# Start-up initialisation of the low-rank constant tiles (`onesr`, `alr`, `wa`) moved from the constant-loading stream to setup

A Trainium2 kernel in Tile, reviewed for correctness before it was run.

## The reference

~~~python
import math
import jax, jax.numpy as jnp
from jax import lax
import numpy as np
D_MODEL = 1024
BATCH = 1
SEQ = 1024
DEPTH = 1
DEC_BATCH = 8
DEC_SEQ = 1
PAST_LEN = 8192
PAGE_SIZE = 128
GLA_HEADS = 4
GLA_KEY = D_MODEL // 2
GLA_VAL = D_MODEL
GLA_DK = GLA_KEY // GLA_HEADS
GLA_DV = GLA_VAL // GLA_HEADS
GLA_LORA = 16
GLA_TAU = 16.0
GLA_CHUNK = 64
RWKV_HEAD = 64
RWKV_WIDTH = D_MODEL
RWKV_HEADS = RWKV_WIDTH // RWKV_HEAD
RWKV_DECAY_LORA = 64
RWKV_AAA_LORA = 64
RWKV_DECAY_SCALE = 0.606531
GLA_SPLITS = (GLA_KEY, GLA_KEY, GLA_VAL, GLA_VAL, GLA_LORA)
RWKV_SPLITS = (RWKV_WIDTH, RWKV_WIDTH, RWKV_WIDTH, RWKV_WIDTH,
               RWKV_DECAY_LORA, RWKV_AAA_LORA)
GLA_COLS = sum(GLA_SPLITS)
RWKV_COLS = sum(RWKV_SPLITS)
GATE_COLS = 2 * D_MODEL
N_IN = GLA_COLS + RWKV_COLS + GATE_COLS
DEEPNORM_ALPHA = (2.0 * DEPTH) ** 0.25
DEEPNORM_BETA = (8.0 * DEPTH) ** -0.25
LN_EPS = 1e-5
GLA_NORM_EPS = 1e-5
RWKV_GN_EPS = 64e-5
L2_EPS = 1e-12
kernel_name = "gla_rwkv7_gated_hybrid_step"
def _split(x, sizes):
    idx = np.cumsum(np.array(sizes))[:-1].tolist()
    return jnp.split(x, idx, axis=-1)
def _layernorm(x, g, b, eps):
    xf = x.astype(jnp.float32)
    mu = jnp.mean(xf, axis=-1, keepdims=True)
    var = jnp.mean(jnp.square(xf - mu), axis=-1, keepdims=True)
    return ((xf - mu) * lax.rsqrt(var + eps) * g + b).astype(x.dtype)
def _to_chunks(t, C):
    B, T, H, Dd = t.shape
    return t.reshape(B, T // C, C, H, Dd).transpose(1, 0, 3, 2, 4)
def _gla_chunked(q, k, v, log_a, S0):
    B, T = q.shape[0], q.shape[1]
    C = min(GLA_CHUNK, T)
    pad = (-T) % C
    if pad:
        pw = ((0, 0), (0, pad), (0, 0), (0, 0))
        q, k, v, log_a = (jnp.pad(t, pw) for t in (q, k, v, log_a))
    qc, kc, vc, gc = (_to_chunks(t, C) for t in (q, k, v, log_a))
    mask = jnp.tril(jnp.ones((C, C), dtype=bool))[:, :, None]
    def step(S, inp):
        qi, ki, vi, gi = inp
        b = jnp.cumsum(gi, axis=2)
        diff = b[:, :, :, None, :] - b[:, :, None, :, :]
        decay = jnp.exp(jnp.where(mask, diff, -jnp.inf))
        A = jnp.einsum('bhid,bhjd,bhijd->bhij', qi, ki, decay)
        o = jnp.einsum('bhij,bhjv->bhiv', A, vi) + jnp.einsum('bhid,bhdv->bhiv', qi * jnp.exp(b), S)
        b_last = b[:, :, -1:, :]
        S_new = jnp.exp(b_last[:, :, 0, :])[..., None] * S + jnp.einsum(
            'bhjd,bhjv->bhdv', ki * jnp.exp(b_last - b), vi)
        return S_new, o
    S, o = lax.scan(step, S0, (qc, kc, vc, gc))
    n = o.shape[0]
    o = o.transpose(1, 0, 3, 2, 4).reshape(B, n * C, GLA_HEADS, GLA_DV)[:, :T]
    return o, S
def _rwkv7_scan(r, w, k, v, kk, a, S0):
    def step(S, inp):
        rt, wt, kt, vt, kkt, at = inp
        sa = jnp.einsum('bhvk,bhk->bhv', S, -kkt)
        S = S * wt[:, :, None, :] + sa[..., None] * (kkt * at)[:, :, None, :] + vt[..., None] * kt[:, :, None, :]
        y = jnp.einsum('bhvk,bhk->bhv', S, rt)
        return S, y
    xs = tuple(jnp.moveaxis(t, 1, 0) for t in (r, w, k, v, kk, a))
    S, ys = lax.scan(step, S0, xs)
    return jnp.moveaxis(ys, 0, 1), S
def _layer(x, S_gla0, S_rwkv0, shift0, w_in, gla_alpha_w2, gla_alpha_b, gla_norm_w,
           rwkv_mu, rwkv_w0, rwkv_w2, rwkv_a0, rwkv_a2, rwkv_k_k, rwkv_k_a, rwkv_r_k,
           rwkv_lnx_w, rwkv_lnx_b, w_up_gla, w_up_rwkv, w_out, ln_g, ln_b):
    B, T, _ = x.shape
    p = jnp.einsum('btd,dn->btn', x, w_in)
    p_gla, p_rwkv, p_gate = _split(p, (GLA_COLS, RWKV_COLS, GATE_COLS))
    q, k, v, g_a, a_lr = _split(p_gla, GLA_SPLITS)
    log_a = jax.nn.log_sigmoid((jnp.einsum('btr,rk->btk', a_lr, gla_alpha_w2) + gla_alpha_b)
                               .astype(jnp.float32)) / GLA_TAU
    hq = lambda t, d: t.astype(jnp.float32).reshape(B, T, GLA_HEADS, d)
    o_gla, S_gla = _gla_chunked(hq(q, GLA_DK) * (GLA_DK ** -0.5), hq(k, GLA_DK), hq(v, GLA_DV),
                                log_a.reshape(B, T, GLA_HEADS, GLA_DK), S_gla0.astype(jnp.float32))
    o_gla = o_gla * lax.rsqrt(jnp.mean(jnp.square(o_gla), axis=-1, keepdims=True) + GLA_NORM_EPS) * gla_norm_w
    o_gla = o_gla.reshape(B, T, GLA_VAL).astype(x.dtype) * jax.nn.silu(g_a)
    prev = jnp.concatenate([shift0[:, None, :].astype(p_rwkv.dtype), p_rwkv[:, :-1]], axis=1)
    pr = p_rwkv + (prev - p_rwkv) * rwkv_mu
    r, kb, vb, g_b, w_lr, aa_lr = _split(pr, RWKV_SPLITS)
    f32 = lambda t: t.astype(jnp.float32)
    w = jnp.exp(-RWKV_DECAY_SCALE * jax.nn.sigmoid(f32(rwkv_w0 + jnp.einsum('btr,rc->btc', jnp.tanh(w_lr), rwkv_w2))))
    a = jax.nn.sigmoid(f32(rwkv_a0 + jnp.einsum('btr,rc->btc', aa_lr, rwkv_a2)))
    kb = f32(kb)
    hr = lambda t: t.reshape(B, T, RWKV_HEADS, RWKV_HEAD)
    kk = hr(kb * rwkv_k_k)
    kk = kk / jnp.maximum(jnp.sqrt(jnp.sum(jnp.square(kk), axis=-1, keepdims=True)), L2_EPS)
    kb = kb * (1.0 + (a - 1.0) * rwkv_k_a)
    rh, kh, vh = hr(f32(r)), hr(kb), hr(f32(vb))
    y, S_rwkv = _rwkv7_scan(rh, hr(w), kh, vh, kk, hr(a), S_rwkv0.astype(jnp.float32))
    mu = jnp.mean(y, axis=-1, keepdims=True)
    var = jnp.mean(jnp.square(y - mu), axis=-1, keepdims=True)
    y = ((y - mu) * lax.rsqrt(var + RWKV_GN_EPS)).reshape(B, T, RWKV_WIDTH) * rwkv_lnx_w + rwkv_lnx_b
    bonus = jnp.sum(rh * kh * rwkv_r_k, axis=-1, keepdims=True) * vh
    y = y + bonus.reshape(B, T, RWKV_WIDTH)
    o_rwkv = y.astype(x.dtype) * jax.nn.silu(g_b)
    gate_a, gate_b = _split(p_gate, (D_MODEL, D_MODEL))
    m = (jax.nn.sigmoid(gate_a) * jnp.einsum('btc,cd->btd', o_gla, w_up_gla)
         + jax.nn.sigmoid(gate_b) * jnp.einsum('btc,cd->btd', o_rwkv, w_up_rwkv))
    out = jnp.einsum('btd,de->bte', m, w_out)
    y_out = _layernorm(DEEPNORM_ALPHA * x + out, ln_g, ln_b, LN_EPS)
    return y_out, S_gla.astype(S_gla0.dtype), S_rwkv.astype(S_rwkv0.dtype), p_rwkv[:, -1].astype(shift0.dtype)
def setup_inputs(seed: int = 0) -> dict:
    key = jax.random.key(seed)
    ks = jax.random.split(key, 26)
    nrm = lambda k, shape, s: s * jax.random.normal(k, shape, jnp.float32)
    L = DEPTH
    return {
        "x_prompt": nrm(ks[0], (BATCH, SEQ, D_MODEL), 1.0),
        "x_sample": nrm(ks[1], (DEC_BATCH, DEC_SEQ, D_MODEL), 1.0),
        "state_gla": nrm(ks[2], (L, DEC_BATCH, GLA_HEADS, GLA_DK, GLA_DV), 0.5),
        "state_rwkv": nrm(ks[3], (L, DEC_BATCH, RWKV_HEADS, RWKV_HEAD, RWKV_HEAD), 0.3),
        "state_rwkv_shift": nrm(ks[4], (L, DEC_BATCH, RWKV_COLS), 1.0),
        "w_in": nrm(ks[5], (L, D_MODEL, N_IN), D_MODEL ** -0.5),
        "gla_alpha_w2": nrm(ks[6], (L, GLA_LORA, GLA_KEY), GLA_LORA ** -0.5),
        "gla_alpha_b": nrm(ks[7], (L, GLA_KEY), 0.5),
        "gla_norm_w": 1.0 + nrm(ks[8], (L, GLA_DV), 0.05),
        "rwkv_mu": jax.random.uniform(ks[9], (L, RWKV_COLS), jnp.float32),
        "rwkv_w0": nrm(ks[10], (L, RWKV_WIDTH), 0.5),
        "rwkv_w2": nrm(ks[11], (L, RWKV_DECAY_LORA, RWKV_WIDTH), RWKV_DECAY_LORA ** -0.5),
        "rwkv_a0": nrm(ks[12], (L, RWKV_WIDTH), 0.5),
        "rwkv_a2": nrm(ks[13], (L, RWKV_AAA_LORA, RWKV_WIDTH), RWKV_AAA_LORA ** -0.5),
        "rwkv_k_k": 0.85 + nrm(ks[14], (L, RWKV_WIDTH), 0.05),
        "rwkv_k_a": 1.0 + nrm(ks[15], (L, RWKV_WIDTH), 0.05),
        "rwkv_r_k": nrm(ks[16], (L, RWKV_HEADS, RWKV_HEAD), 0.1),
        "rwkv_lnx_w": 1.0 + nrm(ks[17], (L, RWKV_WIDTH), 0.05),
        "rwkv_lnx_b": nrm(ks[18], (L, RWKV_WIDTH), 0.02),
        "w_up_gla": nrm(ks[19], (L, GLA_VAL, D_MODEL), DEEPNORM_BETA * GLA_VAL ** -0.5),
        "w_up_rwkv": nrm(ks[20], (L, RWKV_WIDTH, D_MODEL), DEEPNORM_BETA * RWKV_WIDTH ** -0.5),
        "w_out": nrm(ks[21], (L, D_MODEL, D_MODEL), DEEPNORM_BETA * D_MODEL ** -0.5),
        "ln_g": 1.0 + nrm(ks[22], (L, D_MODEL), 0.05),
        "ln_b": nrm(ks[23], (L, D_MODEL), 0.02),
    }
def reference(x_prompt, x_sample, state_gla, state_rwkv, state_rwkv_shift, w_in, gla_alpha_w2,
              gla_alpha_b, gla_norm_w, rwkv_mu, rwkv_w0, rwkv_w2, rwkv_a0, rwkv_a2, rwkv_k_k,
              rwkv_k_a, rwkv_r_k, rwkv_lnx_w, rwkv_lnx_b, w_up_gla, w_up_rwkv, w_out, ln_g, ln_b):
    B = x_prompt.shape[0]
    hp, hs = x_prompt, x_sample
    gla_p, rwkv_p, shift_p, gla_s, rwkv_s, shift_s = [], [], [], [], [], []
    for l in range(DEPTH):
        lp = (w_in[l], gla_alpha_w2[l], gla_alpha_b[l], gla_norm_w[l], rwkv_mu[l], rwkv_w0[l],
              rwkv_w2[l], rwkv_a0[l], rwkv_a2[l], rwkv_k_k[l], rwkv_k_a[l], rwkv_r_k[l],
              rwkv_lnx_w[l], rwkv_lnx_b[l], w_up_gla[l], w_up_rwkv[l], w_out[l], ln_g[l], ln_b[l])
        z_gla = jnp.zeros((B, GLA_HEADS, GLA_DK, GLA_DV), state_gla.dtype)
        z_rwkv = jnp.zeros((B, RWKV_HEADS, RWKV_HEAD, RWKV_HEAD), state_rwkv.dtype)
        z_shift = jnp.zeros((B, RWKV_COLS), state_rwkv_shift.dtype)
        hp, sg, sr, ss = _layer(hp, z_gla, z_rwkv, z_shift, *lp)
        gla_p.append(sg); rwkv_p.append(sr); shift_p.append(ss)
        hs, sg, sr, ss = _layer(hs, state_gla[l], state_rwkv[l], state_rwkv_shift[l], *lp)
        gla_s.append(sg); rwkv_s.append(sr); shift_s.append(ss)
    return (hp, hs, jnp.stack(gla_p), jnp.stack(rwkv_p), jnp.stack(shift_p),
            jnp.stack(gla_s), jnp.stack(rwkv_s), jnp.stack(shift_s))
_drawn_inputs = setup_inputs
def setup_inputs(seed=0):
    import zlib
    import numpy as np
    out = dict(_drawn_inputs(seed))
    spreads = {}
    factors = {'gla_norm_w': 8.0,
     'rwkv_k_k': 4.881,
     'rwkv_r_k': 3.201,
     'rwkv_lnx_w': 8.0,
     'rwkv_lnx_b': 8.0,
     'ln_b': 2.913}
    for name, (base, spread) in spreads.items():
        noise = np.random.default_rng([zlib.crc32(name.encode()), seed]).standard_normal(out[name].shape)
        drawn = base * np.exp(spread * noise) if base else spread * noise
        out[name] = __import__('jax').numpy.asarray(drawn.astype(out[name].dtype))
    for name, factor in factors.items():
        out[name] = (out[name] * factor).astype(out[name].dtype)
    return out
~~~

## The kernel before

This version passed the check below.

Parts that the change does not touch are left out, as marked.

~~~python
import math
from contextlib import ExitStack
from types import SimpleNamespace
import numpy as np
import concourse.bass as bass
import concourse.tile as tile
from concourse import mybir
F32 = mybir.dt.float32
F32R = mybir.dt.float32r
I32 = mybir.dt.int32
U8 = mybir.dt.uint8
AF = mybir.ActivationFunctionType
ALU = mybir.AluOpType
AP = bass.AP
PSUM = bass.MemoryType.PSUM
DRAM = bass.MemoryType.DRAM
P = 128
D = 1024
NK = D // P
TP = 1024
NS = 8
T = TP + NS
HT = TP // 2
PASS = [(0, HT + NS, NS, [(0, 256), (256, 264)]), (HT + NS, HT, 0, [(0, 512)])]
GH, GDK, GDV = 4, 128, 256
RH, RN = 16, 64
NPAIR = RH // 2
C = 64
CV = C + 1
NCH = HT // C
GC = 128
NGC = HT // GC
LAM = 0.606531
OFF_Q, OFF_K, OFF_V, OFF_G, OFF_A = 0, 512, 1024, 2048, 3072
OFF_R = 3088
RCOLS = 4224
NRC = RCOLS // P
OFF_GA = OFF_R + RCOLS
OFF_GB = OFF_GA + D
HALF = HT + NS
SBUF = {
    "row": ([P, HALF], 40), "wide": ([P, NCH * 2 * CV], 4), "gg": ([P, NCH * 4 * CV], 2), "lw": ([P, HT], 2),
    "l2s": ([P, 2 * P], 1), "pc": ([P, NCH], 3), "az": ([P, 2 * HT], 2), "X": ([P, 256], 1),
    "Xt": ([P, P], 1), "Ld": ([P, P], 2), "S": ([P, GDV], 2), "Sp": ([P, CV], 2), "rh": ([P, 2 * CV], 2), "vm": ([P, NCH], 2),
    "sto": ([P, P], 1), "bnd": ([P, 1], 3), "st": ([P, 32], 3), "part": ([P, HALF], 2), "l2p": ([P, 2 * P], 2),
    "pair": ([P, 2, HT // 32], 3),
}
PARTS = ("part", "l2p")
WBUF = {"wpart": ([P, 2, 512], 4), "wraw": ([P, 512], 3)}
BANKS = {"proj": 2, "big": 5, "pch": 1}
KEEP = 0
AHEAD = 4
RAWS = 4
WARM = 9
GROUP = 3
IDLE = 3
RANKW, RANKM = 48, 66
SPARE_ROWS = 11
EARLY_GATES = 13
HOP = {"P": 0.2, "D": 0.418, "G": 0.115, "V": 0.064, "A": 0.14}
SWITCH = 0.092
HOLD = 0.11
TABLE = 1.28
AGE = 1.045
SPARE = 0.411
LANDED = 0.648
BIAS = 0.193
ASIDE = 8.388
PRIO = {"evacuate": 0.39, "pair": 0.3, "turn": 0.5, "chain": 0.42, "norm": 0.1, "x": 0.61, "lora": 0.42, "rank":
        1.25, "head": 0.27, "gate": -0.38, "w": 0.3, "out": 0.04, "state": -0.13, "block": -0.38}
FOR_PE = {"pair": 1.0, "turn": 1.84, "chain": 0.8, "norm": 0.39, "lora": 0.29, "rank": 1.85, "head": 0.89, "gate":
        1.0, "state": 2.11, "out": 0.05}
STAND, SCARCE, PER_ROW = 0.034, 0.249, 0.148
URGENT = 1.707
SIGMOID, EXP = "sigmoid_and_others", "natural_log_exp_and_others"
SETS = {AF.Sigmoid: SIGMOID, AF.Tanh: SIGMOID, AF.Exp: EXP, AF.Ln: EXP}
HS = (slice(0, 64), slice(64, 128))
LEVELS = [1, 2, 4, 8, 16, 32, 64]
MASKED = 6
GLA_EPS = 1e-5
GN_EPS = 64e-5
LN_EPS = 1e-5
ALPHA = 2.0 ** 0.25
KK_SCALE = 65536.0
CST = {}
# ... lines 86 to 89 left out
CST_W = _o
PV = {}
# ... lines 92 to 96 left out
PV_W = _o
# ... lines 98 to 206 left out
class Order:
    def __init__(self, nc):
# ... lines 209 to 212 left out
        self.quads = {"V": {}, "A": {}}
        self.time = dict.fromkeys("PAVGS", 0.0)
        self.port = dict.fromkeys("VG", 0.0)
        self.dma = 0.0
# ... lines 217 to 258 left out
    def advance(self, s):
        while s.op is None:
            if s.cond is not None and not s.cond():
                return
            s.cond = None
# ... lines 264 to 274 left out
    def start(self, op):
        best = None
        for eng, fn, cost in op.ways:
            free, t = self.time[eng] + (SWITCH if eng == "P" and op.tiles != self.tiles else 0.0), 0.0
            for x in (*op.outs, *op.ins):
                at, by = self.ready.get(x.tensor.name, (0.0, None))
                if eng == "S" and by == "D" and x is op.out:
                    continue
                if by != eng:
                    at += HOP.get(by, 0.0) + (SPARE if eng == "P" and by in ("V", "A", "G") else LANDED if by == "D" else 0.0)
                elif eng != "P" and x is not op.out:
                    at += 0.13
                t = max(t, at)
# ... lines 288 to 294 left out
            if len(op.ways) > 1:
                end += BIAS if eng == "V" and "A" in op.ways[0][0] else ASIDE if eng == "G" and "G" in op.port else 0.0
            if best is None or end < best[0]:
                best = end, t
                op.eng, op.fn, op.cost, op.late = eng, fn, cost, max(0.0, late)
# ... lines 300 to 306 left out
    def run(self):
        while self.streams:
# ... lines 309 to 311 left out
            for s in before:
                self.advance(s)
                if s.op is not None:
                    t = self.start(s.op)
                    if s.op.eng == "P":
# ... lines 317 to 319 left out
                    if s.kind in self.urgent:
                        key -= URGENT
                    if s.op.table not in (None, self.table):
                        key += max(0.0, TABLE - AGE * s.op.late)
                    if best is None or key < best[0]:
                        best = key, t, s
            if best is None:
                assert self.streams != before, "streams wait for one another"
                continue
            _, t, s = best
            op, s.op = s.op, None
            cost = op.cost
            if op.table not in (None, self.table):
                cost += TABLE
                self.table = op.table
                self.nc.scalar.preload_act_table_set(self.table)
            op.fn()
            self.time[op.eng] = max(self.time[op.eng], t + cost)
            if op.eng in op.port:
                self.port[op.eng] = t + cost
# ... lines 340 to 354 left out
class Kern(Order):
# ... lines 356 to 359 left out
    def pool(self, name, bufs=1, space=None, side=None):
        kw = {}
        if space is not None:
            kw["space"] = space
        if side is not None:
            kw["side"] = side
        return self.es.enter_context(self.tc.tile_pool(name=name, bufs=bufs, **kw))
    def row(self, n=HALF, keep=0):
        x = yield from self.get("row", 1, keep)
        return x[:, :n]
    def rows(self, count, n=HALF):
        xs = yield from self.get("row", count)
        return [x[:, :n] for x in xs]
# ... lines 373 to 408 left out
    def setup(self):
        nc, a = self.nc, self.a
        E = mybir.EngineType
# ... lines 412 to 418 left out
        for tag, bufs in BANKS.items():
            self.buffers(tag, bufs, lambda tag=tag, bufs=bufs: pp.tile([P, 512], F32, name=tag, bufs=bufs))
        for tag, (shape, bufs) in SBUF.items():
            dt = F32R if tag in PARTS else F32
            self.buffers(tag, bufs, lambda tag=tag, shape=shape, bufs=bufs, dt=dt:
                         r1.tile(shape, dt, name=tag, bufs=bufs))
        for tag, (shape, bufs) in WBUF.items():
            dt = F32 if tag == "wraw" else F32R
            self.buffers(tag, bufs, lambda tag=tag, shape=shape, bufs=bufs, dt=dt:
                         wp.tile(shape, dt, name=tag, bufs=bufs))
        for k in range(NK):
            for v in "hl":
                tag = f"x{v}{k}"
                self.buffers(tag, 1, lambda tag=tag: xp.tile([P, HALF], F32R, name=tag, bufs=1))
        nc.scalar.preload_act_table_set(EXP)
        self.warm, self.cons = cp.tile([P, P], F32, name="warm"), cp.tile([P, CST_W], F32, name="cons")
        nc.vector.memset(self.warm, 0.0)
        idle = pp.tile([P, 512], F32, name="pch", bufs=BANKS["pch"])
        for n in range(WARM):
            nc.tensor.matmul(idle[:, :P], self.warm, self.warm, start=True, stop=True)
        self.pv = cp.tile([P, PV_W], F32, name="pv")
        self.ident = self.cst("ident")
        self.omu = cp.tile([P, NRC], F32, name="omu")
        self.oka = cp.tile([P, 8], F32, name="oka")
        self.nkk = cp.tile([P, 8], F32, name="nkk")
        self.bias = {}
        for n, v in [("glaeps", GLA_EPS), ("gneps", GN_EPS), ("lneps", LN_EPS), ("one", 1.0),
                     ("kkl", 0.5 * math.log(KK_SCALE))]:
            t = cp.tile([P, 1], F32, name="b_" + n)
            nc.vector.memset(t, v)
            self.bias[n] = t
        dbg = getattr(self, "dbg", {})
        self.o_gla = dbg.get("o_gla", None) or self.dr.tile([D, T], F32, name="o_gla")
        self.o_rwkv = dbg.get("o_rwkv", None) or self.dr.tile([D, T], F32, name="o_rwkv")
        self.sg = [[[self.dr.tile([P, PASS[i][1]], F32, name=f"sg{i}{n}{k}") for k in range(NK)] for n in range(2)]
                   for i in range(2)]
        self.mg = [[self.dr.tile([P, PASS[i][1]], F32, name=f"mg{i}{k}") for k in range(NK)] for i in range(2)]
        self.lev = cp.tile([P, 2 * P * MASKED], U8, name="lev")
        self.onesr = cp.tile([P, P], F32R, name="onesr")
        self.headsr = cp.tile([P, P], F32R, name="headsr")
        self.wa = cp.tile([P, NK * RANKW + RANKM - RANKW], F32R, name="wa")
        self.alr = cp.tile([96, HALF], F32R, name="alr")
        self.gw2 = cp.tile([96, GH * GDK], F32R, name="gw2")
        self.GS = [self.dr.tile([P, GDV], F32, name=f"GS{h}") for h in range(GH)]
        self.Sp = [self.dr.tile([P, CV], F32, name=f"Sp{n}") for n in range(NPAIR)]
        self.smp = cp.tile([P, 4, NPAIR, NS], F32, name="smp")
        self.RS = self.dr.tile([4, NS, D], F32, name="RS")
        self.WA = self.dr.tile([2, NS, D], F32, name="WA")
        self.tail = cp.tile([P, NS + 1, NRC], F32, name="tail")
        self.carry = cp.tile([P, NRC], F32, name="carry")
        self.shT = cp.tile([P, NRC, NS], F32, name="shT")
        self.reset = cp.tile([P, NCH * (C + 1)], U8, name="reset")
        nc.vector.memset(self.reset, 1)
        nc.vector.memset(self.reset[:, ::C + 1], 0)
        for tag, n, bufs in (("XT", 2 * HT, 2), ("Yd", HT, 1), ("Xd", HT, 1)):
            ts = [cp.tile([P, n], F32, name=f"{tag}{i}") for i in range(bufs)]
            for t in ts:
                nc.gpsimd.memset(t, 0.0)
            self.fixed(tag, ts)
    def load(self, name, op):
        if name in self.first:
            yield lambda: self.first[0] == name
        yield op
        if name in self.first:
            self.first.remove(name)
    def load_constants(self):
        a, V, E = self.a, self.V, self.E
        row, wa = yield from self.rows(2)
        wa = wa[:, :NK * 16]
        yield from self.load("pv", self.S.dma_start(self.pv, a["pv"]))
        yield from self.load("wa", self.S.dma_start(wa, a["wa"]))
        yield V.memset(row, 1.0)
        yield V.tensor_copy(self.onesr, row[:, :P])
        yield V.memset(row, 0.0)
        yield V.tensor_copy(self.alr, row[0:96])
        self.has.add("alr")
        yield V.tensor_copy(self.wa, row[:, :NK * RANKW + RANKM - RANKW])
        hi, lo = (self.wa[:, :NK * RANKW].rearrange("p (k c) -> p k c", c=RANKW)[:, :, o:o + 16] for o in (0, 32))
        wa3 = wa.rearrange("p (k c) -> p k c", c=16)
        yield V.tensor_copy(hi, wa3)
        yield V.tensor_sub(lo, wa3, hi.bitcast(F32))
        self.free(wa)
        self.has.add("wa")
        yield from self.load("shift", self.S.dma_start(self.shT, a["shiftT"]))
        o = PV["mu"][0]
        yield V.tensor_scalar(self.omu, self.pv[:, o:o + NRC], -1.0, 1.0, ALU.mult, ALU.add)
        o = PV["ka"][0]
        yield V.tensor_scalar(self.oka, self.pv[:, o:o + 8], -1.0, 1.0, ALU.mult, ALU.add)
        o = PV["kk"][0]
        yield V.tensor_scalar(self.nkk, self.pv[:, o:o + 8], -1.0, None, ALU.mult)
        self.has.add("pv")
        yield from self.load("cst", self.S.dma_start(self.cons, a["cst"]))
        raw, heads = row[0:96, :GH * GDK], (yield from self.row(P))
        yield self.S.dma_start(heads, a["heads"])
        for n in range(3):
            yield self.S.dma_start(raw[32 * n:32 * n + 16], a["gla_alpha_w2"])
        yield self.S.dma_start(self.lev, a["lev"])
        yield V.tensor_copy(self.gw2, raw)
        yield V.tensor_sub(self.gw2[64:96], raw[64:96], self.gw2[64:96].bitcast(F32))
        yield V.tensor_copy(self.headsr, heads)
        self.free(row, heads)
        self.has.add("cst")
    def load_x(self, src, i, wait=None, low_rank=False):
        if wait is not None:
            yield wait
        base, n = PASS[i][:2]
        raws, his, xs = [], [], []
        self.xq.append(xs)
        if low_rank:
            self.spawn(self.low_rank(self.ctx[i], xs), "rank")
        def high():
            for k in range(NK):
                yield lambda: len(raws) > k
                h = yield from self.get(f"xh{k}")
                yield self.A.copy(h[:, :n], raws[k])
                his.append(h[:, :n])
        def low():
            for k in range(NK):
                yield lambda: len(his) > k
                lo = yield from self.get(f"xl{k}")
                yield self.E.tensor_sub(lo[:, :n], raws[k], his[k].bitcast(F32))
                self.free(raws[k])
# ... lines 541 to 543 left out
        for k in range(NK):
            yield lambda: k - len(his) < RAWS or low_rank and not i
            raw = yield from self.row(n)
            rows = slice(k * P, (k + 1) * P)
# ... lines 548 to 550 left out
    def load_w(self):
        H = NK // 2
        todo = [(b.src, b.c0, j, b.c.i) for b in self.plan if b.src is not None for j in range(2)]
        todo[1:3] = todo[2:0:-1]
        raws, his, los, kept = [], [], [], {}
# ... lines 556 to 575 left out
        def keep():
            for n in range(count):
                yield lambda: len(los) > n
                w, (_, src, c0, j, i) = los[n], raws[n]
                if src is self.a["w_in"] and i == 0:
                    y = self.dr.tile([P, 2, 512], F32, name=f"w{c0}_{j}")
                    yield self.S.dma_start(y, w.bitcast(F32))
                    kept[c0, j] = y
                self.stored.add(w.tensor.name)
        count = sum(src is not self.a["w_in"] or i == 0 for src, _, _, i in todo)
        self.spawn(high(), "w")
        self.spawn(low(), "w")
# ... lines 588 to 602 left out
    def blocks(self):
        xs = None
        for b in self.plan:
            if b.swap is not None:
                self.spawn(self.load_x(*b.swap), "x")
            if xs is None:
# ... lines 609 to 643 left out
    def first_blocks(self, xs):
# ... lines 645 to 647 left out
            for tt, (t0, n) in enumerate(b.c.tiles):
                ps = yield from self.get("big")
                run.append((b, tt, t0, n, ps, evac))
        w, idle = {}, (yield from self.bank("pch", [P, P]))
        half = len(run) // 2
        for k, part in [(0, run[:half]), (1, run[:half]), (0, run[half:]), (1, run[half:])] + [(k, run) for k in range(2, NK)]:
            yield lambda: len(xs) > k
            for b, tt, t0, n, ps, evac in part:
                q = ps[:, :n]
                if tt == 0 and k % 4 == 0:
                    yield lambda: self.ws
                    w[id(b)] = self.ws.pop(0)
                hi, lo = (w[id(b)][:, v, k % 4 * P:k % 4 * P + P] for v in range(2))
                xh, xl = xs[k]
                yield self.P.matmul(q, hi, xh[:, t0:t0 + n], start=(k == 0), stop=False)
                yield self.P.matmul(q, hi, xl[:, t0:t0 + n], start=False, stop=False)
                yield self.P.matmul(q, lo, xh[:, t0:t0 + n], start=False, stop=(k == NK - 1))
                fin = tt == len(b.c.tiles) - 1
                if fin and k % 4 == 3:
                    yield from self.used(w[id(b)])
                if k == NK - 1:
                    self.spawn(self.evacuate(evac(tt, t0, n, q), ps, b.post if fin else None), "evacuate")
            for _ in range(IDLE if part is not run and part[0] is run[0] else 0):
                yield self.P.matmul(idle, self.warm, self.warm, start=True, stop=True)
            if k == 2:
                self.free(idle)
    def evacuate(self, gen, ps, post):
        yield from gen
        self.free(ps)
        if post is not None:
            post()
    def low_rank(self, c, xs):
        yield lambda: len(xs) == NK and "wa" in self.has
        x_ = yield from self.row(c.n)
        for t0, n in c.tiles:
            q = yield from self.bank("big", [P, n])
            for k in range(NK):
                for v in range(2):
                    yield self.P.matmul(q[:RANKM], self.wa[:, RANKW * k:RANKW * k + RANKM], xs[k][v][:, t0:t0 + n],
                                        start=(k == v == 0), stop=(k == NK - 1 and v == 1))
            x = x_[0:16, t0:t0 + n]
            yield self.C.copy(x, q[0:16])
            yield self.V.tensor_add(x, x, q[32:48])
            self.free(q)
            hi, lo, hi2 = (self.alr[g:g + 16, t0:t0 + n] for g in (0, 32, 64))
            yield lambda: "alr" in self.has and (not c.i or self.decayed == GH)
            yield self.C.copy(hi, x)
            yield self.C.copy(hi2, x)
            yield self.V.tensor_sub(lo, x, hi.bitcast(F32))
            c.alr_ready += 1
        self.free(x_)
    def paired(self, x):
        return x[:, :HT].rearrange("p (a q e) -> p a q e", q=GC, e=2)
    def places(self, x, t0, w, q, paired=True):
        a, n = t0 // (2 * GC), min(w, HT - t0) // (2 * GC)
        y = self.paired(x) if paired else x[:, :HT].rearrange("p (a e q) -> p a q e", e=2, q=GC)
        y, z = y[:, a:a + n], q[:, :n * 2 * GC].rearrange("p (a e q) -> p a e q", e=2, q=GC)
        parts = [(y[:, :, :, 0], z[:, :, 0]), (y[:, :, ::-1, 1], z[:, :, 1])]
        return parts + ([(x[:, HT:t0 + w], q[:, HT - t0:w])] if t0 + w > HT else [])
    def strided(self, x, base, *dims):
        return AP(x.tensor, x.offset + base, [list(x.ap[0]), *(list(d) for d in dims)])
    def gla_row(self, c, rows, scale, paired=None):
        x = yield from self.row(c.n, KEEP)
        rows.append(x)
        def ev(tt, t0, w, q):
            for out, src in [(x[:, t0:t0 + w], q)] if paired is None else self.places(x, t0, w, q, paired):
                yield self.A.activation(out, src, AF.Copy, scale=scale)
        return ev
    def gla_head(self, c, h, rows, g):
        a, n, A, V, E, S_ = self.a, c.n, self.A, self.V, self.E, self.S
        q, k, *v = rows
        yield lambda: self.headed == h + GH * c.i and c.alr_ready == len(c.tiles) and "cst" in self.has
        al, z, AT_, vk1 = yield from self.rows(4, n)
        S = None
        if c.i:
            S = yield from self.get("S")
            yield S_.dma_start(S, self.GS[h])
        vks = z, vk1
        AT_, km_, qp_ = (x[:, :HT] for x in (AT_, k, q))
        for t0, w in c.tiles:
            pz = yield from self.bank("big", [P, w])
            yield self.P.matmul(pz, self.gw2[:, h * GDK:(h + 1) * GDK], self.alr[:, t0:t0 + w], start=True, stop=True)
            for out, src in self.places(z, t0, w, pz):
                yield A.activation(out, src, AF.Identity, bias=self.pvec("gab", h))
            self.free(pz)
        self.decayed += 1
        yield A.activation(al, z, AF.Abs)
        yield A.activation(al, al, AF.Exp, scale=-1.0)
        yield A.activation(al, al, AF.Ln, bias=self.bias["one"])
        yield V.scalar_tensor_tensor(al, z, 0.0, al, ALU.min, ALU.subtract)
        yield E.memset(AT_, 0.0)
# ... lines 739 to 776 left out
        for lv, m in enumerate(LEVELS):
# ... lines 778 to 795 left out
            if len(todo) == GROUP:
# ... lines 797 to 805 left out
                for f, (lv, _, pl) in enumerate(pls):
                    yield from level(lv, pl)
                    if f == GROUP - 1 or f == 3:
                        self.free(banks[f // 4])
                todo = []
        self.free(*more)
        def vk(x):
# ... lines 813 to 817 left out
            VK = vks[x % 2][:, :3 * P]
# ... lines 819 to 821 left out
        VK = yield from vk(0)
        for x in range(NGC):
# ... lines 824 to 827 left out
            for j in range(2):
                yield self.P.matmul(po[:, j], VK[:, j * P:(j + 1) * P], self.paired(AT_)[:, x // 2, :, x % 2],
                                    start=True, stop=(S is None))
                if S is not None:
                    yield self.P.matmul(po[:, j], S[:, j * P:(j + 1) * P], self.paired(qp_)[:, x // 2, :, x % 2],
                                        start=False, stop=True)
# ... lines 834 to 836 left out
            Sn = yield from self.get("S")
            if S is not None:
                yield V.scalar_tensor_tensor(Sn, S, tot[:, x:x + 1], pS, ALU.mult, ALU.add)
                self.free(S)
# ... lines 841 to 843 left out
            S, VK = Sn, VKn
        yield S_.dma_start(self.o["gla_p"][0, 0, h] if c.i else self.GS[h], S)
        self.free(S)
        if not c.i:
            yield from self.gla_sample(h, q, k, v, al, [(AT_, z), (km_, vk1)])
        s0, s1 = z, vk1
# ... lines 850 to 854 left out
        for t0, w in c.tiles:
            pn = yield from self.bank("big", [P, w])
            yield from self.sums(pn, self.onesr, hi[:, t0:t0 + w], lo[:, t0:t0 + w])
            yield A.activation(s1[:, t0:t0 + w], pn, AF.Ln, scale=1.0 / GDV, bias=self.bias["glaeps"])
            self.free(pn)
        self.free(hi, lo)
# ... lines 861 to 870 left out
    def gla_sample(self, h, q, k, v, al, bufs):
# ... lines 872 to 879 left out
        vd = self.dr.tile([NS, GDV], F32, name=f"vd{h}")
        yield self.S.dma_start(vd, vs)
        self.free(vs_)
        W = 2
# ... lines 884 to 934 left out
    def lora_sample(self, lw):
        for hf in range(2):
            l2, *wa = yield from self.rows(3, 512)
            for q, rs in enumerate(HS):
                yield self.S.dma_start(l2[rs], self.a["lora2"][rs, q, 512 * hf:512 * hf + 512])
# ... lines 940 to 942 left out
            for q in range(2):
                yield self.A.copy(wa[q][:NS], pw[q][:NS])
                yield self.S.dma_start(self.WA[q, :, 512 * hf:512 * hf + 512], wa[q][:NS])
                self.free(pw[q], wa[q])
    def tails(self):
        for j in range(3):
# ... lines 949 to 959 left out
    def shift(self, c, j, dst, smp):
# ... lines 961 to 964 left out
        def ev(tt, t0, n, q):
            np_ = n - c.ns if tt == last else n
            yield lambda: "pv" in self.has
            yield A.activation(dst[:, t0:t0 + n], q, AF.Copy, scale=omu)
            if tt < last:
# ... lines 970 to 978 left out
            prev = self.carry[:, j:j + 1] if i else edge["row"] if tt else None
            if prev is not None:
                yield V.scalar_tensor_tensor(dst[:, t0:t0 + 1], prev, mu, dst[:, t0:t0 + 1], ALU.mult, ALU.add)
                if not i:
                    self.free(prev)
            if i == 0 and tt == last:
# ... lines 985 to 990 left out
    def pair(self, c, p, st, gate):
        d = SimpleNamespace()
        yield lambda: len(self.idle["wide"]) > 1 and len(self.idle["az"]) > 0 and len(self.idle["gg"]) > 0 and c.fronts == p and c.lw_ready and "cst" in self.has
        yield from self.front(c, p, st, d)
        yield "turn"
# ... lines 996 to 1005 left out
    def load_l2(self):
        yield lambda: "cst" in self.has
        for _ in self.ctx:
            for p in range(NPAIR):
# ... lines 1010 to 1012 left out
    def front(self, c, p, st, d):
        a, A, V, E = self.a, self.A, self.V, self.E
        BK_, L_ = yield from self.get("wide", 2)
        az, gg = (yield from self.get("az")), (yield from self.get("gg"))
        BK = BK_[:, :2 * HT].rearrange("p (c t) -> p c t", c=NCH)
# ... lines 1018 to 1031 left out
        ta, tb, td, te, Pc_ = yield from self.rows(5)
        ts, tb, Pc_ = (x[:, :NCH * (C + 1)] for x in (ta, tb, Pc_))
        ta, td, te = (x[:, :HT] for x in (ta, td, te))
        ts3, tb3, Pc = (x.rearrange("p (c t) -> p c t", t=C + 1) for x in (ts, tb, Pc_))
        yield A.activation(te, kb, AF.Square, scale=self.pvec("kk", p))
        pw = yield from self.bank("big", [P, HT])
        yield from lora(pw, 0)
        yield E.memset(ts3[:, :, C:], 0.0)
        yield A.activation(ts3[:, :, :C], bc(pw), AF.Sigmoid, bias=self.pvec("w0", p))
        self.free(pw)
        pa = yield from self.bank("big", [P, HT])
        yield from lora(pa, 1)
        yield A.activation(td, pa, AF.Sigmoid, bias=self.pvec("a0", p))
        self.free(pa, l2h, l2l)
        ps = yield from self.head_sums(te)
        yield V.tensor_scalar(te, ps, 1e-24, None, ALU.max)
        self.free(ps)
        yield V.tensor_tensor_scan(tb[:, ::-1], self.reset, ts[:, ::-1], 0.0, ALU.mult, ALU.add)
        yield A.activation(te, te, AF.Ln, scale=KK_SCALE)
        yield A.activation(te, te, AF.Exp, scale=-0.5, bias=self.bias["kkl"])
        yield A.activation(Pc_, tb, AF.Exp, scale=LAM)
        yield A.activation(tb, tb, AF.Exp, scale=-LAM)
# ... lines 1054 to 1072 left out
        H = NCH // 2
# ... lines 1074 to 1082 left out
        NU = 4 * NCH
        LD = self.dr.tile([4, NCH, 32, 32], F32, name=f"LD{c.i}{p}")
# ... lines 1085 to 1094 left out
        L = L_[:, :32 * 32].rearrange("p (s t) -> p s t", t=32)
        X_ = yield from self.get("X")
        X = X_.rearrange("p (i t) -> p i t", t=32)
# ... lines 1098 to 1110 left out
        XT = (yield from self.get("XT")).rearrange("p (c h t) -> p c h t", c=NCH, h=2)
        XD = self.dr.tile([4 * NCH, 32, 32], F32, name=f"XD{c.i}{p}")
# ... lines 1113 to 1117 left out
        H = NCH // 2
        for q in range(2):
            b = slice(32 * q, 32 * q + 32)
            for h in range(2):
                n = 2 * q + h
                yield self.S.dma_start(XT[HS[h]][b, :, h, b], XD[n * NCH:(n + 1) * NCH].rearrange("c s t -> s c t"))
            for x in range(0 if q else H):
                yield self.S.dma_start(Yd[32 * x:32 * x + 32, :, x], XD[2 * NCH + x:4 * NCH:H].rearrange("g s t -> s g t"))
        d.AZ, d.BK, d.G, d.XT, d.v, d.bonus, d.pc, d.L, d.Ld, d.Yd = AZ, BK, GG, XT, st[2], st[1], pc, L_, Ld_, Yd_
        d.y = Pc_[:, :HT]
    def back(self, d):
        GG, XT = d.G, d.XT
        H = NCH // 2
# ... lines 1131 to 1133 left out
        for h in range(2):
            for n in range(2):
                g = 2 * h + n
                yield self.V.transpose(Xd[q[g], :, g], XT[q[2 * h], H * n:H * n + H, h, 0:32])
        pA = yield from self.bank("big", [P, P])
        yield together([self.P.matmul(pA[q[x]], d.Ld[:, x * 32:x * 32 + 32], Xd_[:, x * P:x * P + P], start=True, stop=True)
# ... lines 1140 to 1147 left out
        for h in range(2):
            for n in range(2):
                yield self.C.copy(XT[q[2 * h], H * n:H * n + H, h, 32:64], pZ3[q[2 * h + n]])
        for h, hs in enumerate(HS):
            yield self.E.tensor_mul(GG[hs, :, 0, h], d.AZ[hs, :, 0], d.pc[hs].unsqueeze(2).to_broadcast([C, NCH, C]))
# ... lines 1153 to 1176 left out
    def chain(self, c, p, d):
        A, V = self.A, self.V
        AZ, BK, GG, XT, pc = d.AZ, d.BK, d.G, d.XT, d.pc
        u_, bt_ = d.u, BK
        for h, hs in enumerate(HS):
# ... lines 1182 to 1185 left out
        S = yield from self.get("Sp")
        uf = u_.rearrange("p c h v -> p c (h v)")
        for x in range(NCH):
# ... lines 1189 to 1195 left out
            pu = yield from self.bank("pch", [P, 2, CV])
            yield self.P.matmul(pu, XT[:, x], rh, start=True, stop=True)
            self.free(rh)
            for h, hs in enumerate(HS):
# ... lines 1200 to 1214 left out
        self.free(pY)
        self.free(AZ, BK, u_, GG, XT, pc)
        if c.i:
            self.spawn(self.state(p, S), "state")
# ... lines 1219 to 1221 left out
    def state(self, p, S):
        pt = yield from self.bank("big", [C, P])
        T = yield from self.get("sto")
# ... lines 1225 to 1235 left out
    def norm(self, c, p, d, gate):
        A, V, E = self.A, self.V, self.E
        t, y = d.y, (yield from self.row(HT))
        yield A.activation(y, t, AF.Square)
        ps = yield from self.head_sums(y)
        yield A.activation(y, ps, AF.Ln, scale=1.0 / RN, bias=self.bias["gneps"])
        self.free(ps)
        yield A.activation(y, y, AF.Exp, scale=-0.5)
# ... lines 1244 to 1250 left out
    def rwkv_sample(self):
        a, A, V, E, S_ = self.a, self.A, self.V, self.E, self.S
        NL = len(LANE)
# ... lines 1254 to 1268 left out
        X = X_.rearrange("p (q k) -> p q k", q=6)
# ... lines 1270 to 1284 left out
        yield A.activation(st[:, 0:1], st[:, 0:1], AF.Ln, scale=KK_SCALE)
        yield A.activation(st[:, 0:1], st[:, 0:1], AF.Exp, scale=-0.5, bias=self.bias["kkl"])
        yield V.tensor_scalar(kk, kk, st[:, 0:1], None, ALU.mult)
        yield V.tensor_scalar(tmp, aa, -1.0, None, ALU.add)
# ... lines 1289 to 1298 left out
        W = 8
# ... lines 1300 to 1322 left out
        yield V.bn_aggr(mv, bs)
        yield A.activation(st[:, 2:3], mv[:, 1:2], AF.Ln, bias=self.bias["gneps"])
        yield A.activation(st[:, 2:3], st[:, 2:3], AF.Exp, scale=-0.5)
        yield V.tensor_scalar(y, y, mv[:, 0:1], st[:, 2:3], ALU.subtract, ALU.mult)
# ... lines 1327 to 1330 left out
        OS = self.dr.tile([NS, D], F32, name="OS")
# ... lines 1332 to 1361 left out
    def load_gates(self):
        yield lambda: self.ctx[1].fronts >= NPAIR - 1
        for n in range(2):
            for c in self.ctx:
                for x in range(NK):
                    if x == EARLY_GATES:
                        yield lambda: self.ctx[1].fronts == NPAIR and self.ctx[1].gated == NPAIR + 2 * GH
                    gt = yield from self.row(c.n, SPARE_ROWS)
                    yield self.S.dma_start(gt, self.sg[c.i][n][x])
# ... lines 1371 to 1396 left out
    def load_out(self):
        yield lambda: self.ctx[1].fronts == NPAIR and self.ctx[1].gla_done == GH
        ln = yield from self.get("az")
        yield lambda: self.backs == 2 * NPAIR
# ... lines 1401 to 1405 left out
        for k in range(NK):
            tag = "gg" if k < 2 else "wide" if k < 4 else None
            yield lambda: k < 7 or self.w_done
            if tag == "wide":
                parts = [[x[:, 0:512], x[:, 512:D]] for x in (yield from self.get(tag, 2))]
# ... lines 1411 to 1451 left out
    def residual(self, x0, w):
        z_ = yield from self.get("XT")
        z = [z_[:w, :512], z_[:w, 512:]]
        for j in range(2):
# ... lines 1456 to 1458 left out
    def out_sample(self, xs):
        W, M = 32, 96
# ... lines 1461 to 1478 left out
    def out_part(self, n, parts, z, j, cs, qs, st, x0, banks, done):
        A, V = self.A, self.V
# ... lines 1481 to 1491 left out
        yield V.bn_aggr(mv, st[:, 0:6 * (D // width)])
        yield A.activation(rs, mv[:, 1:2], AF.Ln, bias=self.bias["lneps"][:st.shape[0]])
        yield A.activation(rs, rs, AF.Exp, scale=-0.5)
        dst = self.o["y_p"][0, x0:x0 + P] if x0 < TP else self.o["y_s"].rearrange("b o d -> (b o) d")
        def scaled(c0, cn):
# ... lines 1497 to 1502 left out
            left.pop()
            if not left:
                self.free(*done)
        pieces = [(0, 512), (512, 512)] if parts == 2 else [(0, 512), (512, 256), (768, 256)]
# ... lines 1507 to 1518 left out
    def make_plan(self):
# ... lines 1520 to 1557 left out
        for c in self.ctx:
            self.swap(self.o_gla, c.i, lambda c=c: c.gla_done == GH)
            for x in range(NK):
                self.add(c, lambda c=c, x=x: self.up_row(c, 0, x), self.a["w_up_gla"], x * P)
# ... lines 1562 to 1571 left out
    def needed(self):
        return () if self.ws else ("w",) if "wa" in self.has else ("w", "x")
    def run_all(self):
        self.chained, self.headed, self.decayed, self.backs = -1, 0, 0, 0
        self.first = ["x0", "w0", "x1", "w1", "x2", "x3", "x4", "pv", "w2", "w3", "x5", "x6", "x7", "wa", "shift", "cst"]
        self.has = set()
        self.sampled = self.w_done = False
        self.ups, self.stored = 0, set()
        self.plan, self.xq, self.ws, self.wo, self.gts, self.l2s = [], [], [], [], [], []
        self.setup()
        self.ctx = [SimpleNamespace(i=i, base=b, n=n, ns=ns, tiles=t, gla_done=0, rwkv_done=0, fronts=0, lw_ready=False,
                                    alr_ready=0, merged=0, half=0, gated=0,
                                    rg=[[] for _ in range(NPAIR)], gg=[[] for _ in range(GH)])
                    for i, (b, n, ns, t) in enumerate(PASS)]
        self.make_plan()
        def samples():
            yield lambda: self.ctx[1].fronts > 1 and self.ctx[0].gated == NPAIR + 2 * GH
            yield from self.rwkv_sample()
            yield lambda: self.ctx[1].fronts == NPAIR and self.ctx[1].gated == NPAIR + 2 * GH
            yield from self.tails()
        self.spawn(self.load_constants(), "w")
# ... lines 1593 to 1600 left out
LANE = ["rwkv_w0", "rwkv_a0", "rwkv_k_k", "rwkv_k_a", "rwkv_r_k", "rwkv_lnx_w", "rwkv_lnx_b"]
def blocked(w):
    return np.ascontiguousarray(w.reshape(2, NK // 2, P, -1, P).transpose(3, 0, 2, 1, 4).reshape(-1, 2, P, NK // 2 * P))
def layout(i):
# ... lines 1605 to 1613 left out
    return {
        "cst": cst, "lev": lev, "heads": heads, "pv": f(pv), "xT": xT, "x": f(x), "w_in": f(np.concatenate([blocked(i["w_in"][0][:, :OFF_A]), blocked(i["w_in"][0][:, OFF_R:])])),
        "wa": f(i["w_in"][0][:, OFF_A:OFF_R].reshape(NK, P, 16).transpose(1, 0, 2).reshape(P, NK * 16)),
        "gla_alpha_w2": f(i["gla_alpha_w2"][0]), "state_gla": f(i["state_gla"]), "state_rwkv": f(i["state_rwkv"]),
        "shiftT": f(i["state_rwkv_shift"][0].reshape(NS, NRC, P).transpose(2, 1, 0)),
# ... lines 1619 to 1623 left out
OUTS = [("y_p", (1, TP, D)), ("y_s", (NS, 1, D)), ("gla_p", (1, 1, GH, GDK, GDV)), ("rwkv_p", (1, 1, RH, RN, RN)),
        ("shift_p", (1, 1, RCOLS)), ("gla_s", (1, NS, GH, GDK, GDV)), ("rwkv_s", (1, NS, RH, RN, RN)),
        ("shift_s", (1, NS, RCOLS))]
def kernel(**inputs):
# ... lines 1628 to 1631 left out
    ins = {k: nc.dram_tensor(k, v.shape, mybir.dt.from_np(v.dtype), kind="ExternalInput").ap()
           for k, v in arrays.items()}
    outs = {n: nc.dram_tensor(n, s, F32, kind="ExternalOutput").ap() for n, s in OUTS}
# ... lines 1635 to 1639 left out
~~~

## The change

The start of the kernel spends Vector time filling `onesr`, `alr` and `wa` through a scratch row, while the Scalar engine is idle. The change makes these fills in `setup`: Scalar copies zeros out of the already cleared `XT0` tile, and an Identity activation with bias one makes the ones matrix. The Vector fills and the `"alr"` readiness flag are dropped from the streams, and the cost model's start times for Scalar and GpSimd are set to account for the setup work.

~~~diff
--- before.py
+++ after.py
@@ -473,9 +473,15 @@
         for tag, n, bufs in (("XT", 2 * HT, 2), ("Yd", HT, 1), ("Xd", HT, 1)):
             ts = [cp.tile([P, n], F32, name=f"{tag}{i}") for i in range(bufs)]
             for t in ts:
                 nc.gpsimd.memset(t, 0.0)
+            if tag == "XT":
+                zero = ts[0]
+                nc.scalar.copy(self.wa, zero[:, :NK * RANKW + RANKM - RANKW])
+                nc.scalar.copy(self.alr, zero[0:96, :HALF])
+                nc.scalar.activation(self.onesr, zero[:, :P], AF.Identity, bias=self.bias["one"])
             self.fixed(tag, ts)
+        self.time["A"], self.time["G"] = 1.9, 2.1
     def load(self, name, op):
         if name in self.first:
             yield lambda: self.first[0] == name
         yield op
@@ -486,14 +492,8 @@
         row, wa = yield from self.rows(2)
         wa = wa[:, :NK * 16]
         yield from self.load("pv", self.S.dma_start(self.pv, a["pv"]))
         yield from self.load("wa", self.S.dma_start(wa, a["wa"]))
-        yield V.memset(row, 1.0)
-        yield V.tensor_copy(self.onesr, row[:, :P])
-        yield V.memset(row, 0.0)
-        yield V.tensor_copy(self.alr, row[0:96])
-        self.has.add("alr")
-        yield V.tensor_copy(self.wa, row[:, :NK * RANKW + RANKM - RANKW])
         hi, lo = (self.wa[:, :NK * RANKW].rearrange("p (k c) -> p k c", c=RANKW)[:, :, o:o + 16] for o in (0, 32))
         wa3 = wa.rearrange("p (k c) -> p k c", c=16)
         yield V.tensor_copy(hi, wa3)
         yield V.tensor_sub(lo, wa3, hi.bitcast(F32))
@@ -689,9 +689,9 @@
             yield self.C.copy(x, q[0:16])
             yield self.V.tensor_add(x, x, q[32:48])
             self.free(q)
             hi, lo, hi2 = (self.alr[g:g + 16, t0:t0 + n] for g in (0, 32, 64))
-            yield lambda: "alr" in self.has and (not c.i or self.decayed == GH)
+            yield lambda: (not c.i or self.decayed == GH)
             yield self.C.copy(hi, x)
             yield self.C.copy(hi2, x)
             yield self.V.tensor_sub(lo, x, hi.bitcast(F32))
             c.alr_ready += 1
~~~

## The check

The check is the build for the chip, then a run in the instruction-level simulator with its race detector on. The run must end, and the outputs must be finite and agree with the reference within bounds. The ways it can end:

A. it passes
B. a data race: two accesses to the same memory (SBUF, PSUM or DRAM) that nothing orders, a PSUM bank conflict among them
C. a semaphore race: a wait that different increments can meet, or an increment or clear that is not ordered with a wait and can change what the wait sees
D. deadlock or hang: instructions wait on each other for ever, whether the build finds the cycle, the simulator stops, or the run times out
E. NaN or inf turns up in an output or on the way
F. wrong values: finite, but they differ from the reference by more than the check allows
G. a read of memory that was never written or still holds another tile's data, or an access out of bounds
H. the build refuses the kernel: no space, an operand or instruction that the hardware rules do not allow, or a check of the builder such as low-precision accumulation
I. the chip stops the program with an error

## The review, before the run

**The scratch row (least trust).** `load_constants` takes `row, wa = yield from self.rows(2)`. Before the change `row` was filled with 1.0, then with `V.memset(row, 0.0)`. That second fill had three readers: `alr`, `wa`, and a later one through the alias `raw, heads = row[0:96, :GH * GDK], ...`. The change replaces the first two and removes the memset, but the third reader stays.

The remaining writers of `raw` are three DMAs, `self.S.dma_start(raw[32 * n:32 * n + 16], a["gla_alpha_w2"])` for n = 0, 1, 2. They write partitions 0–15, 32–47 and 64–79. `V.tensor_copy(self.gw2, raw)` then reads partitions 0–95 over 512 columns. Partitions 16–31, 48–63 and 80–95 have no writer in this tile: 48 × 512 = 24,576 elements. `V.tensor_sub(self.gw2[64:96], raw[64:96], ...)` reads the gap 80–95 again. The function is shown whole, and nothing else writes `row`.

What the gap holds depends on the slot. A tile takes its slot at its first write, which is now the first `gla_alpha_w2` DMA. That comes after the `pv`, `wa`, `shift` and `cst` loads, and after `self.free(wa)`. By then `wa`, and probably several raw x rows, have been freed among the 40 `row` buffers.

A reused slot still holds an earlier tile's bytes, which the simulator refuses to let this tile read. A fresh slot holds the NaN fill. Were that read allowed, `gw2` would carry NaN into `self.P.matmul(pz, self.gw2[...], self.alr[...])`, which contracts over all 96 rows. The zero rows of `alr` do not help, because 0 × NaN is NaN, so every GLA decay would be NaN. Neither case can pass.

**New writes in setup: safe.**
- `zero` is `XT0`, with 2·HT = 1024 columns. `wa` needs 8·48 + 18 = 402, `alr` needs 520 on 96 partitions, and `onesr` needs 128. All fit.
- `self.wa`, `self.alr`, `self.onesr` and `self.bias["one"]` are created above the loop, and the bias is already memset.
- Identity(0 + 1) gives exactly 1.0. Zero and one are exact in F32R, and other code already writes F32R from Scalar (`self.A.copy(h[:, :n], raws[k])`).
- Copy and Identity need no particular anchor function. The Trainium skill's "ScalarE: Activation LUTs" page says that cheap functions such as copy and identity are in every set, so the preloaded EXP set serves.

**Ordering.** The GpSimd memset of `XT0` to the three Scalar reads is a dependency that Tile tracks. So are the later DMA writes into `XT0`, the Vector writes of `hi`/`lo` in `wa`, and the writes of the 16-row groups in `alr`. No manual semaphore is added, so there are no counts to balance. The reads leave `XT0` zero, so its off-diagonal blocks are intact.

**Dropped flag.** `"alr" in self.has` is no longer needed, since the zero fill of `alr` is issued before any stream runs. Pass 1 still waits for `self.decayed == GH`. `"wa"`, `"pv"` and `"cst"` are still added, so no stream waits for a missing name.

**Scheduling model.** `self.time["A"], self.time["G"] = 1.9, 2.1` changes issue order and engine choices, not the data flow. The wait conditions do not depend on time, so a new deadlock is unlikely.

**Space and PSUM.** No tile or bank is added. The `pch` and `big` use is unchanged.

The fault is a read of unwritten rows of `raw`. It can be reported as that read. The read comes first, at the copy into `gw2`. The repair is to keep a zero fill of `row` before the three DMAs, or to write `gw2`'s gaps from `zero`.

Chances: A 3%, B 1%, C 0.5%, D 1.5%, E 38%, F 1%, G 54%, H 1%, I 0%.

Forecast: G

## The result

The version read memory that it had not written, or went out of bounds.

~~~text
RuntimeError: Attempt to read data for sbuf tensor row_190 (id: 32) accessed memory that's partially uninitialized
~~~

## The repair

A later version passed the same check. Against the failing version:

~~~diff
--- before.py
+++ after.py
@@ -502,18 +502,19 @@
         yield from self.load("shift", self.S.dma_start(self.shT, a["shiftT"]))
         o = PV["mu"][0]
         yield V.tensor_scalar(self.omu, self.pv[:, o:o + NRC], -1.0, 1.0, ALU.mult, ALU.add)
         o = PV["ka"][0]
         yield V.tensor_scalar(self.oka, self.pv[:, o:o + 8], -1.0, 1.0, ALU.mult, ALU.add)
         o = PV["kk"][0]
         yield V.tensor_scalar(self.nkk, self.pv[:, o:o + 8], -1.0, None, ALU.mult)
         self.has.add("pv")
         yield from self.load("cst", self.S.dma_start(self.cons, a["cst"]))
+        yield self.G.memset(row, 0.0)
         raw, heads = row[0:96, :GH * GDK], (yield from self.row(P))
         yield self.S.dma_start(heads, a["heads"])
         for n in range(3):
             yield self.S.dma_start(raw[32 * n:32 * n + 16], a["gla_alpha_w2"])
         yield self.S.dma_start(self.lev, a["lev"])
         yield V.tensor_copy(self.gw2, raw)
         yield V.tensor_sub(self.gw2[64:96], raw[64:96], self.gw2[64:96].bitcast(F32))
         yield V.tensor_copy(self.headsr, heads)
         self.free(row, heads)
~~~

## Why

The fault is a removed fill that had a third reader.

In the version before, `load_constants` ran `yield V.memset(row, 0.0)`. The zeros were copied into `self.alr` and `self.wa`, and they also stayed in `row`. Later the same tile is used under another name: `raw, heads = row[0:96, :GH * GDK], (yield from self.row(P))`.

The change supplies `alr` and `wa` from `XT0` in `setup` and deletes the fill together with its two visible readers. The use through `raw` still relies on it.

After the change, the only writers of `row` are the three copies in the loop, `self.S.dma_start(raw[32 * n:32 * n + 16], a["gla_alpha_w2"])`.
- n = 0 writes partitions 0–15.
- n = 1 writes partitions 32–47.
- n = 2 writes partitions 64–79.

That is 48 of the 96 partitions of `raw`. Partitions 16–31, 48–63 and 80–95 get nothing. Over 512 columns that is 48 × 512 = 24,576 elements with no writer.

The next reader is `V.tensor_copy(self.gw2, raw)`, which covers all 96 partitions. Half of what it reads was written by the DMAs, and half was not. This fits the message: "sbuf tensor row_190" is a tile of tag `row`, and it is "partially uninitialized". Had that read been allowed, `V.tensor_sub(self.gw2[64:96], raw[64:96], ...)` would have read partitions 80–95 of it again.

The repair adds one line, `yield self.G.memset(row, 0.0)`, before `raw` is taken and before the three DMAs. It writes every partition and all 520 columns of `row`. The DMAs then overwrite their 16-row groups, and Tile orders the overlapping writes. The copy into `gw2` finds zeros in the gaps, as it did in the version that passed.

This is a cure and not a way to quiet the check. The matmul `self.P.matmul(pz, self.gw2[...], self.alr[...])` contracts over all 96 rows, so the gap rows of `gw2` enter the sum and need a defined value. Running the fill on GpSimd keeps it off Vector. That choice of engine is not what removes the fault.

The rest of the change has no part in it. The Scalar copies from `XT0`, the Identity activation that makes `onesr`, the dropped `"alr"` flag and the setting of `self.time["A"]` and `self.time["G"]` all remain in the repaired version, which passed. The removed `V.memset(row, 1.0)` is harmless too, because its only reader was the `onesr` copy, which is now made elsewhere.

The message names the tensor but not the instruction. That the reader is the copy into `gw2` follows from the code and from the one-line repair.

## On a chip

By the code, a chip would multiply whatever bytes lie in the gap rows of `gw2` by the zero rows of `alr`, so finite leftovers add nothing, while leftovers that decode as NaN or infinity would spoil the GLA decay. The harm is therefore possible but depends on old SBUF contents; no chip run is shown.

## The review in hindsight

The review named the fault and the letter. The step that decided it was to follow the deleted `V.memset(row, 0.0)` past its two visible readers to the alias `raw`. It then compared the partitions that the three DMAs write with the 96 that the copy into `gw2` reads. Its finding that half of that read has no writer fits "partially uninitialized" (the message gives no count), and its first suggested repair, a zero fill of `row` before the DMAs, is the one that passed.

There are two real flaws. The second suggested repair, "or to write `gw2`'s gaps from `zero`", is not enough alone: `V.tensor_copy(self.gw2, raw)` would still read the unwritten partitions, so that copy and the subtraction would also have to be narrowed to the written groups (not run). And the review says that the read comes first, at the copy into `gw2`, yet leaves 38% on NaN; that sentence argued for a larger share on G.

## What to carry to other kernels

When a fill of a scratch tile is removed, list every later read of that tile under all its names, slices and aliases, and not only the reads that move with the fill. For each one, set the partitions still written against the partitions read: here three 16-row DMAs left half of a 96-row read without a writer. Padding rows in a matmul operand need a defined value even when the other operand's rows are zero.
